# A change to a kernel

A Trainium2 kernel in Tile. Each change is traced through the code before it is run; then its result is given, and at the end why.

## The inputs

From the reference program:

~~~python
D_MODEL = 1024
BATCH = 1
SEQ = 1024
DEPTH = 1
GRID_W = 64
CTX_LEN = 256
N_MIXERS = 2
M_HEADS = 4
M_DV = D_MODEL // M_HEADS
M_DK = M_DV // 2
M_CHUNK = 128
M_PROJ = 2 * M_HEADS * M_DK + 2 * M_HEADS * M_DV + 4 * M_HEADS
F_GROUPS = 8
F_GROUP_DIM = D_MODEL // F_GROUPS
FFN_DIM = 2816
CONV_W = 3
EPS = 1e-6
kernel_name = "hybrid_mlstm_fourier_dit_block"
_drawn_inputs = setup_inputs
def setup_inputs(seed: int = 0) -> dict:
    key = jax.random.key(seed)
    ks = jax.random.split(key, 24)
    D, F = D_MODEL, FFN_DIM
    NA = (DEPTH + N_MIXERS - 1) // N_MIXERS
    NB = DEPTH // N_MIXERS
    nrm = jax.random.normal
    x = nrm(ks[0], (BATCH, SEQ, D), jnp.float32)
    c = nrm(ks[1], (BATCH, D), jnp.float32)
    ctx = nrm(ks[2], (BATCH, CTX_LEN, D), jnp.float32)
    c_ctx = nrm(ks[3], (D,), jnp.float32)
    ada_w = nrm(ks[4], (DEPTH, D, 6 * D), jnp.float32) * D ** -0.5
    ada_b = 0.02 * nrm(ks[5], (DEPTH, 6 * D), jnp.float32)
    pre_mix_g = 1.0 + 0.05 * nrm(ks[6], (DEPTH, D), jnp.float32)
    post_mix_g = 1.0 + 0.05 * nrm(ks[7], (DEPTH, D), jnp.float32)
    pre_ffn_g = 1.0 + 0.05 * nrm(ks[8], (DEPTH, D), jnp.float32)
    post_ffn_g = 1.0 + 0.05 * nrm(ks[9], (DEPTH, D), jnp.float32)
    ffn_up_w = nrm(ks[10], (DEPTH, D, 2 * F), jnp.float32) * D ** -0.5
    ffn_conv_w = nrm(ks[11], (DEPTH, CONV_W, F), jnp.float32) * CONV_W ** -0.5
    ffn_conv_b = 0.02 * nrm(ks[12], (DEPTH, F), jnp.float32)
    ffn_down_w = nrm(ks[13], (DEPTH, F, D), jnp.float32) * F ** -0.5
    m_in_w = nrm(ks[14], (NA, D, M_PROJ), jnp.float32) * D ** -0.5
    lin_b = 0.02 * nrm(ks[15], (NA, M_PROJ - 4 * M_HEADS), jnp.float32)
    f_base = jnp.linspace(3.0, 6.0, M_HEADS, dtype=jnp.float32)
    gn = 0.1 * nrm(ks[16], (NA, 4, M_HEADS), jnp.float32)
    gate_b = gn + jnp.stack([jnp.zeros_like(f_base), f_base, jnp.zeros_like(f_base), f_base])[None]
    m_in_b = jnp.concatenate([lin_b, gate_b.reshape(NA, 4 * M_HEADS)], axis=-1)
    m_norm_g = 1.0 + 0.05 * nrm(ks[17], (NA, M_HEADS * M_DV), jnp.float32)
    m_out_w = nrm(ks[18], (NA, M_HEADS * M_DV, D), jnp.float32) * (M_HEADS * M_DV) ** -0.5
    f_out_w = nrm(ks[19], (NB, D, D), jnp.float32) * D ** -0.5
    f_out_b = 0.02 * nrm(ks[20], (NB, D), jnp.float32)
    return {"x": x, "c": c, "ctx": ctx, "c_ctx": c_ctx,
            "ada_w": ada_w, "ada_b": ada_b,
            "pre_mix_g": pre_mix_g, "post_mix_g": post_mix_g,
            "pre_ffn_g": pre_ffn_g, "post_ffn_g": post_ffn_g,
            "ffn_up_w": ffn_up_w, "ffn_conv_w": ffn_conv_w, "ffn_conv_b": ffn_conv_b,
            "ffn_down_w": ffn_down_w,
            "m_in_w": m_in_w, "m_in_b": m_in_b, "m_norm_g": m_norm_g, "m_out_w": m_out_w,
            "f_out_w": f_out_w, "f_out_b": f_out_b}
def setup_inputs(seed=0):
    import zlib
    import numpy as np
    out = dict(_drawn_inputs(seed))
    spreads = {}
    factors = {'ffn_conv_b': 7.751}
    for name, (base, spread) in spreads.items():
        noise = np.random.default_rng([zlib.crc32(name.encode()), seed]).standard_normal(out[name].shape)
        drawn = base * np.exp(spread * noise) if base else spread * noise
        out[name] = __import__('jax').numpy.asarray(drawn.astype(out[name].dtype))
    for name, factor in factors.items():
        out[name] = (out[name] * factor).astype(out[name].dtype)
    return out
~~~

## The kernel

This version passes the check below. Parts that the changes do not touch are left out, as marked.

~~~python
from contextlib import ExitStack
import concourse.bass as bass
import concourse.tile as tile
from concourse import bass_utils, mybir
from concourse.masks import make_identity
from concourse._compat import with_exitstack
F32 = mybir.dt.float32
F32R = mybir.dt.float32r
AF = mybir.ActivationFunctionType
ALU = mybir.AluOpType
AX = mybir.AxisListType
P = 128
D = 1024
T = 1024
TC = 256
H = 4
DK = 128
DV = 256
VA = DV + 2
F = 2816
KT = D // P
NF = F // P
NCH = T // P
NJ = NCH + 2
GW = 64
EPS = 1e-6
NEG = -1.0e30
U_Q, U_K, U_O = 0, 4, 8
U_V = 16
U_OUT = U_V + 6
U_UP = U_OUT + 8
U_DN = U_UP + 2 * NF
N_UNITS = U_DN + NF
C_ADAB = 0
C_QB, C_KB, C_OB = 48, 52, 56
C_NG = 64
C_PREMIX, C_POSTMIX, C_PREFFN, C_POSTFFN = 72, 80, 88, 96
C_CW = 104
C_CB = C_CW + 3 * NF
N_COLS = C_CB + NF
@with_exitstack
def kernel_body(
# ... lines 43 to 53 stand in the diff
):
# ... lines 55 to 61 stand in the diff
    PS = psum.tile([P, 8, 512], F32, name="PS")
    O_QKV = (0, 4884)
    O_CB = O_QKV[1] + 4884
# ... lines 65 to 77 stand in the diff
    make_identity(nc, ident)
    ones = const.tile([P, 1], F32, name="ones")
    dve.memset(ones, 1.0)
    mhalf = const.tile([P, 4], F32, name="mhalf")
    dve.memset(mhalf, -0.5)
    cols = const.tile([P, N_COLS], F32, name="cols")
    nc.sync.dma_start(cols, cols_in)
    mask = const.tile([P, 2, P], F32, name="mask")
    dve.memset(mask, 0.0)
    pool.affine_select(mask[:, 0], mask[:, 0], pattern=[[1, P]], compare_op=ALU.is_ge,
                       fill=NEG, base=0, channel_multiplier=-1)
    pool.affine_select(mask[:, 1], mask[:, 1], pattern=[[-1, P]], compare_op=ALU.is_ge,
                       fill=NEG, base=0, channel_multiplier=1)
    qkb = const.tile([P, 4], F32, name="qkb")
    KS = DK ** -0.5
    dve.tensor_scalar(qkb, cols[:, C_KB:C_KB + 4], KS, None, op0=ALU.mult)
    A1 = const.tile([P, 2, KT], F32, name="A1")
    B1 = const.tile([P, 2, KT], F32, name="B1")
    A2 = const.tile([P, KT], F32, name="A2")
    B2 = const.tile([P, KT], F32, name="B2")
# ... lines 98 to 124 stand in the diff
        pe.matmul(o, lh, rl, start=False, stop=False)
        pe.matmul(o, ll, rh, start=False, stop=last)
    def mtile_k(bank, un, kt, t0, n, first, last):
        hi, lo = un
        mm3(PS[:, bank, :n],
            (hi[:, kt * P:(kt + 1) * P], lo[:, kt * P:(kt + 1) * P]),
            (xT(kt, 0, t0, n), xT(kt, 1, t0, n)), first, last)
    def q_ap(h, t0, n):
        o = O_QKV[h % 2]
        return a(o + t0, n)
    def k_ap(h, t0, n):
        o = O_QKV[h % 2] + 1024
        return a(o + t0, n)
    def v_ap(h):
        o = O_QKV[h % 2] + 2304
        return a(o, NJ * VA).rearrange("p (c v) -> p c v", v=VA)
    def evac_q(h, bank, t0, n):
# ... lines 142 to 169 stand in the diff
        s = accs[:, 0:1] if which == 0 else accs[:, 2:3]
        t = accs[:, 1:2] if which == 0 else accs[:, 3:4]
        ada_unit(2 * kt, which, s)
        ada_unit(2 * kt + 1, which, t)
        dve.scalar_tensor_tensor(s, s, cols[:, C_ADAB + 2 * kt:C_ADAB + 2 * kt + 1], ones,
# ... lines 175 to 206 stand in the diff
        return acc_i[0]
    B_TR, B_S, B_NUM, B_DC = 3, 4, 5, 7
    GT = const.tile([P, NJ, 16], F32, name="GT")
# ... lines 210 to 216 stand in the diff
    def v_chunk(h, vu, n, c):
        bank = acc_bank()
        for kt in range(KT):
            (hi, lo), o = vu[kt]
            mm3(PS[:, bank, :n],
                (xT(kt, 0, c * P, P), xT(kt, 1, c * P, P)),
                (hi[:, o:o + n], lo[:, o:o + n]), kt == 0, kt == KT - 1)
        dve.tensor_tensor(v_ap(h)[:, c, 0:DV], PS[:, bank, :DV], vb[:, :DV], op=ALU.add)
        if h == 0:
            j = c - 8 if c >= 8 else c + 2
            dve.tensor_tensor(GT[:, j], PS[:, bank, DV:272], vb[:, DV:272], op=ALU.add)
    def load_vb(h):
        nc.sync.dma_start(vb[:, :DV], vbias_in[:, h * DV:(h + 1) * DV].broadcast_to([P, DV]))
# ... lines 230 to 248 stand in the diff
            if not rest:
                return
            u = rest.pop(0)
            i = u - 16
            ada_unit(u, 0, accs[:, 4 + i:5 + i])
            if not rest:
                b = cols[:, C_ADAB + 16:C_ADAB + 48]
                r = accs[:, 4:36]
                dve.tensor_tensor(r, r, b, op=ALU.add)
                dve.tensor_copy(B2, accs[:, 4:12])
                dve.scalar_tensor_tensor(A2, accs[:, 12:20], 1.0, cols[:, C_PREFFN:C_PREFFN + KT],
# ... lines 260 to 275 stand in the diff
    a_t = const.tile([P, P], F32, name="a_t")
    def g4(t):
        return t.rearrange("p (d r) -> p d r", d=2)[:, :, :40].rearrange("p d (h j) -> p d h j", h=4)
    gtmp = [O_BC + i * P for i in range(14)]
    cum = a(gtmp[0], 2 * P).rearrange("p (d t) -> p d t", d=2)
    dve.tensor_scalar(cum, mask, 1.0, None, op0=ALU.add)
    dve.tensor_scalar(cum, cum, 0.0, None, op0=ALU.max)
    LI, FF, E1, LF, BB, ML, MM, CMR, CMT, Z1, Z2 = [a(o, P) for o in gtmp[2:13]]
    for t in (LI, FF, u_t):
        dve.memset(t, 0.0)
    for t, o in ((LI, 0), (FF, 4)):
        g = g4(t)
        dve.tensor_copy(g[:, 0], GT[:, :, o:o + 4].rearrange("p j h -> p h j"))
        dve.tensor_copy(g[:, 1, :, 0:2], GT[:, 1::-1, 8 + o:12 + o].rearrange("p j h -> p h j"))
        dve.tensor_copy(g[:, 1, :, 2:], GT[:, 9:1:-1, 8 + o:12 + o].rearrange("p j h -> p h j"))
    dve.scalar_tensor_tensor(E1, FF, -1.0, FF, op0=ALU.mult, op1=ALU.min)
    act.activation(E1, E1, AF.Exp)
    act.activation(E1, E1, AF.Ln, bias=1.0)
    dve.scalar_tensor_tensor(LF, FF, 0.0, E1, op0=ALU.min, op1=ALU.subtract)
    gb = PS[:, B_TR]
    for d in range(2):
        pe.matmul(gb[:, d * 64:(d + 1) * 64], cum[:, d], LF[:, d * 64:(d + 1) * 64], start=True, stop=True)
    pe.matmul(gb[:, 128:256], ones.broadcast_to([P, P]), LF, start=True, stop=True)
    dve.tensor_copy(BB, gb[:, 0:128])
    dve.tensor_copy(Z1, gb[:, 128:256])
    dve.tensor_tensor(u_t, LI, BB, op=ALU.subtract)
    pe.transpose(gb[:, 0:128], u_t, ident)
# ... lines 303 to 309 left out
    pe.transpose(gb[:, 0:128], CMR, ident)
    pe.matmul(gb[:, 128:256], cml.broadcast_to([P, P]), ident, start=True, stop=True)
    dve.tensor_copy(CMT, gb[:, 0:128])
    dve.tensor_copy(E1, gb[:, 128:256])
    dve.tensor_scalar(g4(E1)[:, :, :, 0], g4(E1)[:, :, :, 0], 0.0, None, op0=ALU.max)
    dve.memset(LF, 0.0)
    dve.memset(g4(LF)[:, :, :, 0], NEG)
    dve.tensor_copy(g4(LF)[:, 0, :, 1:], g4(Z1)[:, 0, :, :9])
    dve.tensor_copy(g4(LF)[:, 1, :, 1:], g4(Z1)[:, 1, :, :9])
    dve.tensor_tensor_scan(ML, LF, E1, 0.0, op0=ALU.add, op1=ALU.max)
    dve.memset(MM, 0.0)
    for d in range(2):
        dve.tensor_tensor(g4(MM)[:, d, :, 1:], g4(ML)[:, d, :, :9], g4(Z1)[:, d, :, :9], op=ALU.add)
    dve.tensor_tensor(a_t, MM, ML, op=ALU.subtract)
    dve.tensor_tensor(ws_t, u_t, ML, op=ALU.subtract)
    dve.tensor_tensor(CMT, CMT, MM, op=ALU.max)
    dve.tensor_tensor(Z1, MM, CMT, op=ALU.subtract)
    dve.scalar_tensor_tensor(fl_t, BB, -1.0, CMT, op0=ALU.mult, op1=ALU.subtract)
    act.activation(a_t, a_t, AF.Exp)
    act.activation(ws_t, ws_t, AF.Exp)
    act.activation(fl_t, fl_t, AF.Exp)
    act.activation(Z1, Z1, AF.Exp)
    pe.transpose(gb[:, 0:128], CMT, ident)
    pe.transpose(gb[:, 128:256], Z1, ident)
    mw = a(O_BC + 2048, 2 * P)
# ... lines 335 to 343 stand in the diff
            c = j + 8 if j < 2 else j - 2
        else:
            c = 9 - j
        ctr[0] += 1
        kp = wk(1024 + (ctr[0] % 3) * P, P)
        col = 64 * d + 10 * h + j
        pe.transpose(PS[:, B_TR, :P], k_ap(h, c * P, P), ident)
        act.activation(kp, PS[:, B_TR, :P], AF.Copy, scale=ws_t[:, col:col + 1])
        pe.matmul(PS[:, B_DC, :257], kp, v_ap(h)[:, c, :257], start=True, stop=True)
        if src is None:
            dve.tensor_copy(dst, PS[:, B_DC, :257])
        else:
            dve.scalar_tensor_tensor(dst, src, a_t[:, col:col + 1], PS[:, B_DC, :257],
                                     op0=ALU.mult, op1=ALU.add)
    def cb(i):
        return a(O_CB + i * VA, 257)
    def cf(i):
        return a(O_CF + (i % 2) * VA, 257)
    bci = [0]
    def mlstm(h):
        bc = []
        for half in range(2):
            o = O_BC + (bci[0] % 2) * 2048
            bci[0] += 1
            t = a(o, 2048).rearrange("p (d j m t) -> p d j m t", d=2, j=4, m=2)
            bc.append(t)
        def load_bc(half):
            t = bc[half]
            for d in range(2):
                j0 = (2 + 4 * half) if d == 0 else (6 - 4 * half)
                r0 = 64 * d + 10 * h + j0
# ... lines 375 to 386 stand in the diff
        for j in range(2, 9):
            i = 9 - j
            state_step(h, 1, j, cb(i), cb(i - 1))
        state_step(h, 0, 0, None, cf(0))
        state_step(h, 0, 1, cf(0), cf(1))
        load_bc(1)
        for i in range(NCH):
            half, sl = i // 4, i % 4
            t = bc[half]
            slots = (sl, 3 - sl)
            cst = (cf(i + 1), cb(i))
            E = wk((i % 2) * 512, 256).rearrange("p (d t) -> p d t", d=2)
            sT = wk((i % 2) * 512 + 256, 256).rearrange("p (d t) -> p d t", d=2)
            colj = (10 * h + 2 + i, 64 + 10 * h + 9 - i)
            pe.matmul(PS[:, B_S, :P], k_ap(h, i * P, P), q_ap(h, i * P, P), start=True, stop=True)
            for d in range(2):
                act.activation(E[:, d], t[:, d, slots[d], 0], AF.Exp, bias=u_t[:, colj[d]:colj[d] + 1])
            dve.tensor_tensor(sT, E, PS[:, B_S:B_S + 1, :P].broadcast_to([P, 2, P]), op=ALU.mult)
            for d in range(2):
                pe.matmul(PS[:, B_NUM + d, :257], t[:, d, slots[d], 1], cst[d], start=True, stop=False)
            for d in range(2):
                pe.matmul(PS[:, B_NUM + d, :257], sT[:, d], v_ap(h)[:, i, :257], start=False, stop=True)
            if i < NCH - 1:
                state_step(h, 0, 2 + i, cf(i + 1), cf(i))
            den = PS[:, B_NUM:B_NUM + 2, 256]
            r = st[:, 32 + 4 * (i % 2):34 + 4 * (i % 2)]
            step = colj[1] - colj[0]
# ... lines 414 to 463 stand in the diff
        for c in range(2):
            for j in range(4):
                ct = 4 * c + j
# ... lines 467 to 569 stand in the diff
        return aTs[f][:, lo]
    pair = [0]
    def ffn_up(f):
        bg = (pair[0] % 4) * 2
        pair[0] += 1
        for s, b in ((0, bg), (1, bg + 1)):
            hi, lo = unit(w[U_UP + 2 * f + s])
            for kt in range(KT):
                mm3(PS[:, b], (hi[:, kt * P:(kt + 1) * P], lo[:, kt * P:(kt + 1) * P]),
                    (x2(kt, 0), x2(kt, 1)), kt == 0, kt == KT - 1)
        gc = FB[:, f % 2]
        cw = [cols[:, C_CW + t * NF + f:C_CW + t * NF + f + 1] for t in range(3)]
        act.activation(gc, PS[:, bg], AF.Identity, scale=cw[1], bias=cols[:, C_CB + f:C_CB + f + 1])
        g3 = PS[:, bg].rearrange("p (r t) -> p r t", t=GW)
        c3 = gc.rearrange("p (r t) -> p r t", t=GW)
        dve.scalar_tensor_tensor(c3[:, :, 1:], g3[:, :, :GW - 1], cw[0], c3[:, :, 1:], op0=ALU.mult, op1=ALU.add)
        dve.scalar_tensor_tensor(c3[:, :, :GW - 1], g3[:, :, 1:], cw[2], c3[:, :, :GW - 1], op0=ALU.mult, op1=ALU.add)
        act.activation(gc, gc, AF.Silu)
        af = FB[:, 2 + f % 2]
        dve.tensor_tensor(af, gc, PS[:, bg + 1], op=ALU.mult)
        split(aT(f, 0), aT(f, 1), af)
    for half in range(2):
# ... lines 592 to 608 stand in the diff
    wi = g["m_in_w"][0]
    bi = g["m_in_b"][0]
    def col(v):
        return v.reshape(-1, P).T
    def mt(m):
        return m.reshape(KT, P, P).transpose(1, 0, 2).reshape(P, KT * P)
    units = []
    for base, n in ((0, 4), (512, 4), (2048, 8)):
        for i in range(n):
            units.append(mt(wi[:, base + i * P:base + (i + 1) * P]))
    for h in range(1, H):
        for hf in range(2):
            m = wi[hf * 512:(hf + 1) * 512, 1024 + h * DV:1024 + (h + 1) * DV]
            units.append(m.reshape(4, P, DV).transpose(1, 0, 2).reshape(P, 1024))
    def ku(m):
        return m.reshape(2, P, 512).transpose(1, 0, 2).reshape(P, 1024)
    wo = g["m_out_w"][0]
    for ch in range(2):
        for k in range(4):
            units.append(ku(wo[k * 256:(k + 1) * 256, ch * 512:(ch + 1) * 512]))
    up = g["ffn_up_w"][0]
    for f in range(NF):
        units.append(mt(up[:, F + f * P:F + (f + 1) * P]))
        units.append(mt(up[:, f * P:(f + 1) * P]))
    dn = g["ffn_down_w"][0]
    for ch in range(2):
# ... lines 635 to 640 stand in the diff
    for i, (k0, k1) in enumerate(((0, 3), (3, 6), (6, 8))):
        wv0[i, :, :(k1 - k0) * 272] = wv[k0:k1].transpose(1, 0, 2).reshape(P, -1)
    aw = g["ada_w"][0].T.reshape(6, KT, P, D)
    ab = g["ada_b"][0].reshape(6, KT, P)
    order = []
    for kt in range(KT):
        order += [(1, kt), (0, kt)]
    for part in (3, 4, 2, 5):
        order += [(part, kt) for kt in range(KT)]
    ada = np.stack([aw[p_, k] for p_, k in order])
    adab = np.stack([ab[p_, k] for p_, k in order], axis=1)
    cw = g["ffn_conv_w"][0]
    cols = np.concatenate(
        [adab, col(bi[0:512]), col(bi[512:1024]), col(bi[2048:3072]), col(g["m_norm_g"][0]),
         col(g["pre_mix_g"][0]), col(g["post_mix_g"][0]), col(g["pre_ffn_g"][0]), col(g["post_ffn_g"][0]),
# ... lines 656 to 666 stand in the diff
    import concourse.tile as _tile
    from concourse import mybir as _mybir
    from concourse.bass_utils import run_bass_kernel_spmd as _run
    packed = _pack(inputs)
    nc = _bacc.Bacc("TRN2", target_bir_lowering=False, num_devices=1)
    arrays, args = {}, []
    for name in _ARGS:
        v = _np.ascontiguousarray(packed[name])
        arrays[f"in_{name}_dram"] = v
        args.append(nc.dram_tensor(f"in_{name}_dram", v.shape, _mybir.dt.from_np(v.dtype), kind="ExternalInput").ap())
    args.append(nc.dram_tensor("out_0_dram", (T, D), F32, kind="ExternalOutput").ap())
    with _tile.TileContext(nc) as tc:
        kernel_body(tc, *args)
    r = _run(nc, [arrays], core_ids=[0])
    got = r.results[0]["out_0_dram"]
    return got.reshape(1, T, D)
~~~

## The check

Each version is built for the chip and then run in the instruction-level simulator with its race detector on. The run must end, and the outputs must be finite and agree with the reference within bounds. A version can fail by a data race, a semaphore race, a deadlock, NaN or inf, wrong values, a read of memory that it has not written, or a refusal by the build. The simulator fills memory that was never written with NaN and refuses most reads of bytes that still belong to an earlier tile. Tile gives a tile its slot at its first write; tiles of one tag take their slots in the order in which the code first writes them, while other ready work may be reordered; a deadlock over slots is found when the kernel is built.

## Change 1, to the kernel above

~~~diff
--- before.py
+++ after.py
@@ -43,11 +43,15 @@
     ctx: ExitStack,
     tc: tile.TileContext,
     x: bass.AP,
+    x_perm: bass.AP,
+    xT_in: bass.AP,
     ctx_in: bass.AP,
+    ctxT_in: bass.AP,
     crow: bass.AP,
     ada: bass.AP,
     cols_in: bass.AP,
     vbias_in: bass.AP,
+    wp0: bass.AP,
     wv0: bass.AP,
     w: bass.AP,
     out: bass.AP,
@@ -55,7 +59,7 @@
     nc = tc.nc
     pe, act, dve, pool = nc.tensor, nc.scalar, nc.vector, nc.gpsimd
     const = ctx.enter_context(tc.tile_pool(name="const", bufs=1))
-    wraw = ctx.enter_context(tc.tile_pool(name="wraw", bufs=4))
+    wraw = ctx.enter_context(tc.tile_pool(name="wraw", bufs=3))
     whl = ctx.enter_context(tc.tile_pool(name="whl", bufs=3))
     psum = ctx.enter_context(tc.tile_pool(name="psum", bufs=1, space=bass.MemoryType.PSUM))
     dram = ctx.enter_context(tc.tile_pool(name="dram", bufs=1, space=bass.MemoryType.DRAM))
@@ -65,13 +69,14 @@
     O_CF = O_CB + NCH * VA
     O_BC = O_CF + 2 * VA
     O_WK = O_BC + 2 * 2048
-    N_MIX = O_WK + 3328
+    N_MIX = O_WK + 4736
     mixer = ExitStack()
-    xpool = ExitStack()
+    left = ExitStack()
     MIX = mixer.enter_context(
         tc.tile_pool(name="mix", bufs=1, side="right", reuse_waits="tile")).tile([P, N_MIX], F32, name="MIX")
-    XT = xpool.enter_context(
-        tc.tile_pool(name="xt", bufs=1, side="left", reuse_waits="tile")).tile([P, KT * 2560], F32R, name="XT")
+    lpool = left.enter_context(tc.tile_pool(name="lpool", bufs=1, side="left", reuse_waits="tile"))
+    XT = [lpool.tile([P, KT, 2, 512], F32R, name=f"XT{i}", tag=f"half{i}") for i in range(2)]
+    XTC = lpool.tile([P, KT, 2, 256], F32R, name="XTC", tag="ctx")
     def a(off, n):
         return MIX[:, off:off + n]
     ident = const.tile([P, P], F32, name="ident")
@@ -98,27 +103,29 @@
     G12 = const.tile([P, 2, KT], F32, name="G12")
     accs = const.tile([P, 64], F32, name="accs")
     st = const.tile([P, 64], F32, name="st")
-    hsp = dram.tile([T, D], F32, name="hsp")
+    hsp = dram.tile([2, D, 512], F32, name="hsp")
     osp = dram.tile([KT, 2, P, 512], F32, name="osp")
-    x1sp = dram.tile([T, D], F32, name="x1sp")
+    x1sp = dram.tile([2, 4, P, D], F32, name="x1sp")
+    x2sp = dram.tile([2, D, 512], F32, name="x2sp")
     mwsp = dram.tile([P, 2 * P], F32, name="mwsp")
     def load_raw(src, n=1024):
         raw = wraw.tile([P, 1024], F32, name="raw")
         nc.sync.dma_start(raw[:, :n], src)
         return raw
-    def unit(src, n=1024):
+    def unit(src, n=1024, eng=dve):
         raw = load_raw(src, n)
         hi = whl.tile([P, 1024], F32R, name="whi")
         lo = whl.tile([P, 1024], F32R, name="wlo")
         act.copy(hi[:, :n], raw[:, :n])
-        dve.tensor_tensor(lo[:, :n], raw[:, :n], hi.bitcast(F32)[:, :n], op=ALU.subtract)
+        eng.tensor_tensor(lo[:, :n], raw[:, :n], hi.bitcast(F32)[:, :n], op=ALU.subtract)
         return hi, lo
     def xT(kt, lo, t0, n):
-        o = kt * 2560 + lo * 1280 + t0
-        return XT[:, o:o + n]
-    def split(dst_hi, dst_lo, src):
+        if t0 >= T:
+            return XTC[:, kt, lo, t0 - T:t0 - T + n]
+        return XT[t0 // 512][:, kt, lo, t0 % 512:t0 % 512 + n]
+    def split(dst_hi, dst_lo, src, eng=dve):
         act.copy(dst_hi, src)
-        dve.tensor_tensor(dst_lo, src, dst_hi.bitcast(F32), op=ALU.subtract)
+        eng.tensor_tensor(dst_lo, src, dst_hi.bitcast(F32), op=ALU.subtract)
     def mm3(o, lhs, rhs, first, last):
         (lh, ll), (rh, rl) = lhs, rhs
         pe.matmul(o, lh, rh, start=first, stop=False)
@@ -142,28 +149,45 @@
         act.activation(q_ap(h, t0, n), PS[:, bank, :n], AF.Identity, bias=cols[:, C_QB + h:C_QB + h + 1])
     def evac_k(h, bank, t0, n):
         act.activation(k_ap(h, t0, n), PS[:, bank, :n], AF.Identity, bias=qkb[:, h:h + 1], scale=KS)
-    O_SILX = O_WK + 2304
+    O_V0 = O_QKV[0] + 2304
     O_V1 = O_QKV[1] + 2304
-    O_SILC = O_V1 + 1024
-    O_XN = O_CB
-    sil = [a(O_SILX, 1024), a(O_SILC, 1024)]
+    sil = [a(O_WK + 3712, 1024), a(O_V1, 1024)]
+    RS = a(O_WK, T + TC)
+    crow_sb = [a(O_QKV[0] + i * 1024, 1024)[0:1] for i in range(2)]
+    onesrow = const.tile([1, P], F32, name="onesrow")
+    dve.memset(onesrow, 1.0)
     for i in range(2):
-        nc.sync.dma_start(sil[i], crow[i:i + 1].broadcast_to([P, 1024]))
-    for i in range(2):
-        act.activation(sil[i], sil[i], AF.Silu)
-    def xn(i):
-        return a(O_XN + i * 1024, 1024)
+        nc.sync.dma_start(crow_sb[i], crow[i:i + 1])
+        act.activation(crow_sb[i], crow_sb[i], AF.Silu)
+    def bcast_sil(i, bank):
+        for c in range(2):
+            sl = slice(c * 512, (c + 1) * 512)
+            pe.matmul(PS[:, bank + c], onesrow, crow_sb[i][:, sl], start=True, stop=True)
+            act.copy(sil[i][:, sl], PS[:, bank + c])
+    bcast_sil(0, 4)
+    bcast_sil(1, 4)
     def rstd_of(dst, ssum, n, width=1):
         dve.tensor_scalar(dst, ssum, 1.0 / n, EPS, op0=ALU.mult, op1=ALU.add)
         pool.tensor_tensor(dst, dst, mhalf[:, :width], op=ALU.pow)
-    junk_p = O_V1
-    def norm_tile(slot, src, s):
-        nc.sync.dma_start(xn(slot), src)
-        act.activation(a(junk_p, 1024), xn(slot), AF.Square, accum_out=st[:, s:s + 1])
-        rstd_of(st[:, s:s + 1], st[:, s:s + 1], D)
-        dve.tensor_scalar(xn(slot), xn(slot), st[:, s:s + 1], None, op0=ALU.mult)
+    def stat(i, src):
+        xs = a(x_slots[i], 1024)
+        nc.sync.dma_start(xs, src)
+        act.activation(xs, xs, AF.Square, accum_out=st[:, i:i + 1])
+        rstd_of(st[:, i:i + 1], st[:, i:i + 1], D)
+    def stat_rows(s0, n, bank):
+        for i in range(n):
+            pe.matmul(PS[:, bank, i * P:(i + 1) * P], st[:, s0 + i:s0 + i + 1].broadcast_to([P, P]), ident,
+                      start=True, stop=True)
+        act.copy(RS[:, s0 * P:(s0 + n) * P], PS[:, bank, :n * P])
+    ada_i = [0]
+    ada_slots = []
     def ada_unit(u, which, dst):
-        raw = load_raw(ada[u])
+        if ada_slots:
+            ada_i[0] += 1
+            raw = a(ada_slots[ada_i[0] % len(ada_slots)], 1024)
+            nc.sync.dma_start(raw, ada[u])
+        else:
+            raw = load_raw(ada[u])
         dve.scalar_tensor_tensor(raw, raw, 1.0, sil[which], op0=ALU.mult, op1=ALU.mult,
                                  accum_out=dst)
     def ada_mix(kt, which):
@@ -175,32 +199,46 @@
                                  op0=ALU.add, op1=ALU.add)
         dve.tensor_tensor(A1[:, which, kt:kt + 1], s, cols[:, C_PREMIX + kt:C_PREMIX + kt + 1], op=ALU.mult)
         dve.tensor_tensor(B1[:, which, kt:kt + 1], t, cols[:, C_ADAB + 2 * kt + 1:C_ADAB + 2 * kt + 2], op=ALU.add)
-    for i in range(NCH):
-        norm_tile(i, x[i * P:(i + 1) * P, :], i)
-    def make_xT(kt, which, half, bank, tmp):
-        n, t0, base = (512, half * 512, half * 4) if which == 0 else (256, 1024, 0)
-        for j in range(n // P):
-            pe.transpose(PS[:, bank, j * P:(j + 1) * P], xn(base + j)[:, kt * P:(kt + 1) * P], ident)
-        tm = a(tmp, n)
-        act.activation(tm, PS[:, bank, :n], AF.Identity, scale=A1[:, which, kt:kt + 1], bias=B1[:, which, kt:kt + 1])
-        split(xT(kt, 0, t0, n), xT(kt, 1, t0, n), tm)
-    first_units = []
+    xs_i = [0]
+    def make_xT(kt, which, t0, n, src, slots):
+        xs_i[0] += 1
+        xt = a(slots[xs_i[0] % len(slots)], n)
+        nc.sync.dma_start(xt, src)
+        dve.scalar_tensor_tensor(xt, xt, A1[:, which, kt:kt + 1], RS[:, t0:t0 + n], op0=ALU.mult, op1=ALU.mult)
+        tm = a(O_WK + T + TC + (xs_i[0] % 2) * 512, n)
+        act.activation(tm, xt, AF.Identity, bias=B1[:, which, kt:kt + 1])
+        split(xT(kt, 0, t0, n), xT(kt, 1, t0, n), tm, pool)
+    oi = [0]
+    def evac_o(ft, off=3712):
+        def f(bank, t0, n):
+            oi[0] += 1
+            ob = a(O_WK + off + (oi[0] % 2) * 512, 512)
+            act.activation(ob.rearrange("p (q c r) -> p c q r", q=4, c=4),
+                           PS[:, bank].rearrange("p (c q r) -> p c q r", c=4, q=4),
+                           AF.Identity, bias=cols[:, C_OB + ft:C_OB + ft + 1])
+            act.dma_start(osp[ft, t0 // 512], ob)
+        return f
+    x_slots = [O_CB, O_CB + 1024, O_WK + 2688, O_WK + 1408,
+               O_CB, O_CB + 1024, O_BC, O_BC + 1024, O_BC + 2048, O_BC + 3072]
+    ada_slots[:] = [O_BC, O_BC + 1024, O_BC + 2048, O_BC + 3072]
+    ada_mix(0, 0)
+    for i in range(4):
+        stat(i, x[i * P:(i + 1) * P, :])
+    stat_rows(0, 4, 7)
     for kt in range(KT):
-        ada_mix(kt, 0)
-        if kt < 3:
-            first_units.append(unit(w[(U_Q, U_K, U_Q + 1)[kt]]))
-        for half in range(2):
-            make_xT(kt, 0, half, 6 + half, O_V1 + half * 512)
-        if kt < 2:
-            continue
-        for kk in ([0, 1, 2] if kt == 2 else [kt]):
-            for ui in range(3):
-                for half in range(2):
-                    mtile_k(2 * ui + half, first_units[ui], kk, half * 512, 512, kk == 0, kk == KT - 1)
-    for half in range(2):
-        evac_q(0, half, half * 512, 512)
-        evac_k(0, 2 + half, half * 512, 512)
-        evac_q(1, 4 + half, half * 512, 512)
+        if kt:
+            ada_mix(kt, 0)
+        make_xT(kt, 0, 0, 512, xT_in[kt, :, 0:512], [O_V0 + i * 512 for i in range(3)])
+        hi, lo = unit(wp0[kt])
+        for m in range(8):
+            mm3(PS[:, m], (hi[:, m * P:(m + 1) * P], lo[:, m * P:(m + 1) * P]),
+                (xT(kt, 0, 0, 512), xT(kt, 1, 0, 512)), kt == 0, kt == KT - 1)
+    evac_q(0, 0, 0, 512)
+    evac_k(0, 1, 0, 512)
+    evac_q(1, 2, 0, 512)
+    evac_k(1, 3, 0, 512)
+    for m in range(4):
+        evac_o(m, 2688)(4 + m, 0, 512)
     acc_i = [0]
     def acc_bank():
         acc_i[0] = (acc_i[0] + 1) % 3
@@ -210,7 +248,7 @@
     vb = const.tile([P, 272], F32, name="vb")
     def v_units(h):
         if h == 0:
-            us = [unit(wv0[0][:, :816], 816), unit(wv0[1][:, :816], 816), unit(wv0[2][:, :544], 544)]
+            us = [unit(wv0[0][:, :816], 816), unit(wv0[1][:, :816], 816, pool), unit(wv0[2][:, :544], 544, pool)]
             return [(us[kt // 3], (kt % 3) * 272) for kt in range(KT)], 272
         us = [unit(w[U_V + 2 * (h - 1)]), unit(w[U_V + 2 * (h - 1) + 1])]
         return [(us[kt // 4], (kt % 4) * 256) for kt in range(KT)], 256
@@ -230,19 +268,6 @@
         if h == 0:
             nc.sync.dma_start(vb[:, DV:272], vbias_in[:, D:D + 16].broadcast_to([P, 16]))
         dve.memset(v_ap(h)[:, :, DV:VA], 1.0)
-    load_vb(0)
-    vu0, nv0 = v_units(0)
-    for c in range(4):
-        v_chunk(0, vu0, nv0, c)
-    for i in range(2):
-        norm_tile(i, ctx_in[i * P:(i + 1) * P, :], 8 + i)
-    for c in range(4, NCH):
-        v_chunk(0, vu0, nv0, c)
-    for kt in range(KT):
-        ada_mix(kt, 1)
-        make_xT(kt, 1, 0, 6 + kt % 2, O_V1 + (kt % 2) * 512)
-    for c in (8, 9):
-        v_chunk(0, vu0, nv0, c)
     rest = list(range(16, 48))
     def ada_rest(n):
         for _ in range(n):
@@ -260,16 +285,49 @@
                                          op0=ALU.add, op1=ALU.mult)
                 dve.tensor_tensor(G12[:, 0], accs[:, 20:28], cols[:, C_POSTMIX:C_POSTMIX + KT], op=ALU.mult)
                 dve.tensor_tensor(G12[:, 1], accs[:, 28:36], cols[:, C_POSTFFN:C_POSTFFN + KT], op=ALU.mult)
-    def mtile(idx, evac, blocks):
-        un = unit(w[idx])
+    def mtile(idx, evac, blocks, eng=dve):
+        un = unit(w[idx], 1024, eng)
         for t0, n in blocks:
             bank = acc_bank()
             for kt in range(KT):
                 mtile_k(bank, un, kt, t0, n, kt == 0, kt == KT - 1)
             evac(bank, t0, n)
     LAT = [(0, 512), (512, 512)]
+    LAT0 = [(0, 512)]
+    LAT1 = [(512, 512)]
+    YT, HS = [], []
     CTX = [(1024, 256)]
-    mtile(U_K, lambda b, t0, n: evac_k(0, b, t0, n), CTX)
+    v1_slots = [O_V1 + 1024 + i * 512 for i in range(3)]
+    mtile(U_O + 4, evac_o(4, 2688), LAT0, pool)
+    mtile(U_O + 5, evac_o(5, 2688), LAT0, pool)
+    mtile(U_O + 6, evac_o(6, 2688), LAT0, pool)
+    mtile(U_O + 7, evac_o(7, 2688), LAT0, pool)
+    for i in range(4, 8):
+        stat(i, x[i * P:(i + 1) * P, :])
+    pass
+    load_vb(0)
+    pass
+    stat_rows(4, 4, B_TR)
+    for kt in range(KT):
+        make_xT(kt, 0, 512, 512, xT_in[kt, :, 512:1024], v1_slots)
+    pass
+    vu0, nv0 = v_units(0)
+    for c in range(4):
+        v_chunk(0, vu0, nv0, c)
+    for i in range(2):
+        stat(8 + i, ctx_in[i * P:(i + 1) * P, :])
+    for c in range(4, NCH):
+        v_chunk(0, vu0, nv0, c)
+    stat_rows(8, 2, B_TR)
+    mtile(U_Q, lambda b, t0, n: evac_q(0, b, t0, n), LAT1, pool)
+    for kt in range(KT):
+        ada_mix(kt, 1)
+        make_xT(kt, 1, 1024, 256, ctxT_in[kt], v1_slots)
+    vu0, nv0 = v_units(0)
+    for c in (8, 9):
+        v_chunk(0, vu0, nv0, c)
+    mtile(U_K, lambda b, t0, n: evac_k(0, b, t0, n), LAT1 + CTX, pool)
+    ada_slots.clear()
     u_t = const.tile([P, P], F32, name="u_t")
     ws_t = const.tile([P, P], F32, name="ws_t")
     fl_t = const.tile([P, P], F32, name="fl_t")
@@ -335,9 +393,12 @@
     dve.tensor_scalar(mw[:, 0:128], gb[:, 0:128], -1.0, None, op0=ALU.mult)
     dve.tensor_copy(mw[:, 128:256], gb[:, 128:256])
     pool.dma_start(mwsp, mw)
-    hss = const.tile([P, NCH, H], F32, name="hss")
+    hss = const.tile([P, H, NCH], F32, name="hss")
     def wk(o, n):
         return a(O_WK + o, n)
+    def hbuf(g):
+        return wk(1408 + (g % 5) * 256, 256)
+    HT = wk(2688, 1024).rearrange("p (b c r) -> p b c r", b=8, c=4)
     ctr = [0]
     def state_step(h, d, j, src, dst):
         if d == 0:
@@ -375,12 +436,12 @@
                 src = mwsp[r0:r0 + 4].rearrange("(o r) m -> o (r m)", o=1).broadcast_to([P, 1024])
                 nc.sync.dma_start(t[:, d].rearrange("p j m t -> p (j m t)"), src)
             for d in range(2):
-                pool.tensor_tensor(t[:, d, :, 0], t[:, d, :, 0],
+                dve.tensor_tensor(t[:, d, :, 0], t[:, d, :, 0],
                                    mask[:, d:d + 1].broadcast_to([P, 4, P]), op=ALU.add)
                 qv = q_ap(h, half * 512, 512).rearrange("p (c t) -> p c t", c=4)
                 if d == 1:
                     qv = qv[:, ::-1]
-                pool.tensor_tensor(t[:, d, :, 1], t[:, d, :, 1], qv, op=ALU.mult)
+                dve.tensor_tensor(t[:, d, :, 1], t[:, d, :, 1], qv, op=ALU.mult)
         load_bc(0)
         state_step(h, 1, 0, None, cf(0))
         state_step(h, 1, 1, cf(0), cb(7))
@@ -414,50 +475,65 @@
             dve.tensor_tensor(r, den, fl_t[:, colj[0]:colj[1] + 1:step], op=ALU.max)
             dve.scalar_tensor_tensor(r, den, -1.0, r, op0=ALU.mult, op1=ALU.max)
             dve.reciprocal(r, r)
-            hb = wk(1408 + (i % 3) * 256, 256)
+            hb = hbuf(h * NCH + i)
             act.activation(hb, PS[:, B_NUM, :256], AF.Copy, scale=r[:, 0:1])
             dve.scalar_tensor_tensor(hb, PS[:, B_NUM + 1, :256], r[:, 1:2], hb, op0=ALU.mult, op1=ALU.add)
-            act.activation(E.rearrange("p d t -> p (d t)"), hb, AF.Square, accum_out=hss[:, i, h:h + 1])
-            pool.dma_start(hsp[i * P:(i + 1) * P, h * DV:(h + 1) * DV], hb)
-    oi = [0]
-    def evac_o(ft):
-        def f(bank, t0, n):
-            oi[0] += 1
-            ob = wk(2304 + (oi[0] % 2) * 512, 512)
-            act.activation(ob, PS[:, bank], AF.Identity, bias=cols[:, C_OB + ft:C_OB + ft + 1])
-            pool.dma_start(osp[ft, t0 // 512], ob)
-        return f
+            act.activation(E.rearrange("p d t -> p (d t)"), hb, AF.Square, accum_out=hss[:, h, i:i + 1])
+            if sl == 3:
+                s = hss[:, h, i - 3:i + 1]
+                rstd_of(s, s, DV, 4)
+                for c in range(4):
+                    hb = hbuf(h * NCH + i - 3 + c)
+                    dve.tensor_scalar(hb, hb, s[:, c:c + 1], None, op0=ALU.mult)
+                    dve.transpose(HT[:, :, c], hb)
+            if sl == 3:
+                for q in range(4):
+                    dst = hsp[half, h * DV:(h + 1) * DV, q * P:(q + 1) * P]
+                    act.dma_start(dst.rearrange("(b f) t -> f b t", f=32),
+                                   HT[q * 32:(q + 1) * 32].rearrange("p b c r -> p b (c r)"))
     def proj(h):
         if h > 1:
             mtile(U_Q + h, lambda b, t0, n: evac_q(h, b, t0, n), LAT)
-            ada_rest(2)
-        mtile(U_K + h, lambda b, t0, n: evac_k(h, b, t0, n), LAT + CTX)
-        ada_rest(8)
+        else:
+            mtile(U_Q + h, lambda b, t0, n: evac_q(h, b, t0, n), LAT1)
+        ada_rest(2 if h > 1 else 0)
+        mtile(U_K + h, lambda b, t0, n: evac_k(h, b, t0, n), (LAT if h > 1 else LAT1) + CTX)
+        ada_rest(2)
         load_vb(h)
         vu, nv = v_units(h)
         for c in range(10):
             v_chunk(h, vu, nv, c)
-            ada_rest(3)
+            ada_rest(1)
     for h in range(H):
         mlstm(h)
         if h < H - 1:
             proj(h + 1)
         else:
+            YT.append(lpool.tile([P, KT, 2, 512], F32R, name="YT0", tag="half0"))
+            HS.append(lpool.tile([P, 2, 2, 2, 512], F32, name="HS", tag="ctx"))
             for ft in range(KT):
-                mtile(U_O + ft, evac_o(ft), LAT)
+                mtile(U_O + ft, evac_o(ft), LAT1)
+    def yT(half, ft, lo):
+        return YT[half][:, ft, lo]
+    def make_yT(half):
+        for f2 in range(KT // 2):
+            hn, sg = HS[0][:, f2 % 2, 0], HS[0][:, f2 % 2, 1]
+            nc.sync.dma_start(hn, hsp[half, f2 * 256:(f2 + 1) * 256].rearrange("(e p) t -> p e t", p=P))
+            nc.sync.dma_start(sg, osp[2 * f2:2 * f2 + 2, half].rearrange("e p t -> p e t"))
+            act.activation(sg, sg, AF.Sigmoid)
+            for e in range(2):
+                ft = 2 * f2 + e
+                dve.scalar_tensor_tensor(hn[:, e], hn[:, e], cols[:, C_NG + ft:C_NG + ft + 1], sg[:, e],
+                                         op0=ALU.mult, op1=ALU.mult)
+                split(yT(half, ft, 0), yT(half, ft, 1), hn[:, e])
+    make_yT(0)
+    YT.append(lpool.tile([P, KT, 2, 512], F32R, name="YT1", tag="half1"))
     mixer.close()
-    xpool.close()
-    mout = ExitStack()
-    ypool = mout.enter_context(tc.tile_pool(name="ypool", bufs=1, side="left", reuse_waits="tile"))
-    YT = ypool.tile([P, 2 * KT * 1024], F32R, name="YT")
-    HN = ypool.tile([P, 4, 512], F32, name="HN")
-    SG = ypool.tile([P, 2, 512], F32, name="SG")
-    YF = ypool.tile([P, 2, 512], F32, name="YF")
-    G1 = ypool.tile([P, D], F32, name="G1")
     fpool = ctx.enter_context(tc.tile_pool(name="fpool", bufs=1, side="right", reuse_waits="tile"))
     YB = fpool.tile([P, 4, D], F32, name="YB")
     XL = fpool.tile([P, 2, D], F32, name="XL")
     FB = fpool.tile([P, 4, 512], F32, name="FB")
+    G1 = fpool.tile([P, D], F32, name="G1")
     G2 = fpool.tile([P, D], F32, name="G2")
     X2 = fpool.tile([P, KT * 1024], F32R, name="X2")
     for g, o in ((0, G1), (1, G2)):
@@ -467,103 +543,84 @@
                 pe.matmul(PS[:, 4 + c, j * P:(j + 1) * P], G12[:, g, ct:ct + 1].broadcast_to([P, P]), ident,
                           start=True, stop=True)
             act.copy(o[:, c * 512:(c + 1) * 512], PS[:, 4 + c])
-    def yT(half, ft, lo):
-        o = half * 8192 + ft * 1024 + lo * 512
-        return YT[:, o:o + 512]
     def yb(i):
         return YB[:, i]
-    hrs = const.tile([P, NCH, H], F32, name="hrs")
-    sg_i = [0]
-    def make_yT(half):
-        for q in range(4):
-            i = half * 4 + q
-            rstd_of(hrs[:, i], hss[:, i], DV, 4)
-        for fh in range(2):
-            tiles = []
-            for q in range(4):
-                i = half * 4 + q
-                t = HN[:, q]
-                nc.sync.dma_start(t, hsp[i * P:(i + 1) * P, fh * 512:(fh + 1) * 512])
-                for hh in range(2):
-                    h = fh * 2 + hh
-                    dve.tensor_scalar(t[:, hh * DV:(hh + 1) * DV], t[:, hh * DV:(hh + 1) * DV],
-                                      hrs[:, i, h:h + 1], None, op0=ALU.mult)
-                tiles.append(t)
-            for f4 in range(4):
-                ft = fh * 4 + f4
-                sg_i[0] += 1
-                sg = SG[:, sg_i[0] % 2]
-                nc.sync.dma_start(sg, osp[ft, half])
-                act.activation(sg, sg, AF.Sigmoid)
-                bank = 4 + sg_i[0] % 4
+    def out_gemm(units, nk, lhs, ss, grow, finish, last=False):
+        nu = nk // 2
+        def block(un, k0, q, ch):
+            hi, lo = un
+            for kk in range(2):
+                k = k0 + kk
+                mm3(PS[:, 4 * ch + q], (lhs(k, 0)[:, q * P:(q + 1) * P], lhs(k, 1)[:, q * P:(q + 1) * P]),
+                    (hi[:, kk * 512:(kk + 1) * 512], lo[:, kk * 512:(kk + 1) * 512]), k == 0, k == nk - 1)
+        for ch in range(2):
+            tail = 3 if (last and ch == 1) else 0
+            for u in range(nu - tail):
+                un = unit(w[units + ch * nu + u])
                 for q in range(4):
-                    pe.transpose(PS[:, bank, q * P:(q + 1) * P], tiles[q][:, f4 * P:(f4 + 1) * P], ident)
-                yf = YF[:, sg_i[0] % 2]
-                dve.scalar_tensor_tensor(yf, PS[:, bank], cols[:, C_NG + ft:C_NG + ft + 1], sg,
-                                         op0=ALU.mult, op1=ALU.mult)
-                split(yT(half, ft, 0), yT(half, ft, 1), yf)
-    def out_gemm(units, nk, kper, lhs, ss, after):
-        for ch in range(2):
-            for k0 in range(0, nk, kper):
-                hi, lo = unit(w[units + (ch * nk + k0) // kper])
-                for kk in range(kper):
-                    k = k0 + kk
-                    for q in range(4):
-                        mm3(PS[:, 4 * ch + q],
-                            (lhs(k, 0)[:, q * P:(q + 1) * P], lhs(k, 1)[:, q * P:(q + 1) * P]),
-                            (hi[:, kk * 512:(kk + 1) * 512], lo[:, kk * 512:(kk + 1) * 512]),
-                            k == 0, k == nk - 1)
+                    block(un, 2 * u, q, ch)
+            if tail:
+                uns = [unit(w[units + ch * nu + u]) for u in range(nu - tail, nu)]
+                for q in range(4):
+                    for i, un in enumerate(uns):
+                        block(un, 2 * (nu - tail + i), q, ch)
+                    finish(q)
+            elif ch == 1:
+                for q in range(4):
+                    finish(q)
             if ch == 0:
                 for q in range(4):
                     act.activation(yb(q)[:, 512:], PS[:, q], AF.Square, accum_out=ss[:, q:q + 1])
-                    dve.tensor_copy(yb(q)[:, :512], PS[:, q])
-            after(ch)
-    def post_norm(ss, grow, res, finish):
-        for q in range(4):
-            xl = XL[:, q % 2]
-            nc.sync.dma_start(xl, res(q))
-            act.activation(yb(q)[:, 512:], PS[:, 4 + q], AF.Square, accum_out=ss[:, 4 + q:5 + q])
-            s = ss[:, q:q + 1]
-            dve.tensor_tensor(s, s, ss[:, 4 + q:5 + q], op=ALU.add)
-            rstd_of(s, s, D)
-            dve.scalar_tensor_tensor(yb(q)[:, 512:], PS[:, 4 + q], s, grow[:, 512:], op0=ALU.mult, op1=ALU.mult)
-            dve.scalar_tensor_tensor(yb(q)[:, :512], yb(q)[:, :512], s, grow[:, :512], op0=ALU.mult, op1=ALU.mult)
-            dve.tensor_tensor(yb(q), yb(q), xl, op=ALU.add)
-            finish(q)
+                    dve.tensor_scalar(ss[:, q:q + 1], ss[:, q:q + 1], D * EPS, None, op0=ALU.add)
+                    dve.tensor_tensor(yb(q)[:, :512], PS[:, q], grow[:, :512], op=ALU.mult)
+    def post_norm(q, ss, grow, res):
+        xl = XL[:, q % 2]
+        res(xl)
+        act.activation(yb(q)[:, 512:], PS[:, 4 + q], AF.Square, accum_out=ss[:, 4 + q:5 + q])
+        s = ss[:, 4 + q:5 + q]
+        dve.tensor_scalar(s, s, ss[:, q:q + 1], 1.0 / D, op0=ALU.add, op1=ALU.mult)
+        pool.tensor_tensor(s, s, mhalf[:, 0:1], op=ALU.pow)
+        dve.scalar_tensor_tensor(yb(q)[:, 512:], PS[:, 4 + q], s, grow[:, 512:], op0=ALU.mult, op1=ALU.mult)
+        dve.scalar_tensor_tensor(yb(q)[:, :512], yb(q)[:, :512], s, xl[:, :512], op0=ALU.mult, op1=ALU.add)
+        dve.tensor_tensor(yb(q)[:, 512:], yb(q)[:, 512:], xl[:, 512:], op=ALU.add)
     ss_m = const.tile([P, 8], F32, name="ss_m")
     rs2 = const.tile([P, NCH], F32, name="rs2")
     def x2(kt, lo):
         o = kt * 1024 + lo * 512
         return X2[:, o:o + 512]
-    def scale_rows(q, i):
-        dve.tensor_scalar(yb(q), yb(q), rs2[:, i:i + 1], None, op0=ALU.mult)
-    def make_xT2():
-        for kt in range(KT):
-            bank = 4 + kt % 4
-            for q in range(4):
-                pe.transpose(PS[:, bank, q * P:(q + 1) * P], yb(q)[:, kt * P:(kt + 1) * P], ident)
-            tm = FB[:, kt % 2]
-            act.activation(tm, PS[:, bank], AF.Identity, scale=A2[:, kt:kt + 1], bias=B2[:, kt:kt + 1])
-            split(x2(kt, 0), x2(kt, 1), tm)
+    def make_xT2(half):
+        for k2 in range(KT // 2):
+            t = FB[:, 2 * (k2 % 2):2 * (k2 % 2) + 2]
+            nc.sync.dma_start(t, x2sp[half, k2 * 256:(k2 + 1) * 256].rearrange("(e p) t -> p e t", p=P))
+            for e in range(2):
+                kt = 2 * k2 + e
+                act.activation(t[:, e], t[:, e], AF.Identity, scale=A2[:, kt:kt + 1], bias=B2[:, kt:kt + 1])
+                split(x2(kt, 0), x2(kt, 1), t[:, e], pool if half == 0 else dve)
+    stage = []
     def mixer_out(half):
         def finish(q):
+            if not stage:
+                stage.append(lpool.tile([P, 32, 4, 32], F32, name="TS", tag="half0"))
+            TS = stage[0]
+            post_norm(q, ss_m, G1, lambda t: nc.sync.dma_start(t, x_perm[half, q]))
             i = half * 4 + q
-            pool.dma_start(x1sp[i * P:(i + 1) * P], yb(q))
-            act.activation(FB[:, 2:4].rearrange("p a b -> p (a b)"), yb(q), AF.Square, accum_out=rs2[:, i:i + 1])
+            pool.dma_start(x1sp[half, q], yb(q))
+            xn = HS[0][:, q % 2].rearrange("p a b t -> p (a b t)")[:, :1024]
+            act.activation(xn, yb(q), AF.Square, accum_out=rs2[:, i:i + 1])
             rstd_of(rs2[:, i:i + 1], rs2[:, i:i + 1], D)
-            if half == 0:
-                scale_rows(q, i)
-        def after(ch):
-            if ch == 1:
-                post_norm(ss_m, G1, lambda q: x[(half * 4 + q) * P:(half * 4 + q + 1) * P], finish)
-                if half == 0:
-                    make_xT2()
-        out_gemm(U_OUT, KT, 2, lambda k, lo: yT(half, k, lo), ss_m, after)
-    make_yT(0)
+            act.activation(xn, yb(q), AF.Copy, scale=rs2[:, i:i + 1])
+            dve.transpose(TS[:, :, q], xn)
+            if q == 3:
+                for c in range(4):
+                    dst = x2sp[half, :, c * P:(c + 1) * P]
+                    act.dma_start(dst.rearrange("(b f) t -> f b t", f=32),
+                                  TS[c * 32:(c + 1) * 32].rearrange("p b q r -> p b (q r)"))
+        out_gemm(U_OUT, KT, lambda k, lo: yT(half, k, lo), ss_m, G1, finish)
     make_yT(1)
     mixer_out(0)
+    make_xT2(0)
     mixer_out(1)
-    mout.close()
+    left.close()
     apool = ctx.enter_context(tc.tile_pool(name="apool", bufs=1, side="left", reuse_waits="tile"))
     aTs = [apool.tile([P, 2, 512], F32R, name=f"aT{f}") for f in range(NF)]
     def aT(f, lo):
@@ -592,17 +649,15 @@
         for f in range(NF):
             ffn_up(f)
         if half == 0:
-            for q in range(4):
-                nc.sync.dma_start(yb(q), x1sp[(4 + q) * P:(5 + q) * P])
-                scale_rows(q, 4 + q)
-            make_xT2()
+            make_xT2(1)
         def finish(q, half=half):
             i = half * 4 + q
+            def res(t):
+                for k in range(4):
+                    nc.sync.dma_start(t[k * 32:(k + 1) * 32], x1sp[half, k, q * 32:(q + 1) * 32])
+            post_norm(q, ss_m, G2, res)
             pool.dma_start(out[i * P:(i + 1) * P], yb(q))
-        def after(ch, half=half, finish=finish):
-            if ch == 1:
-                post_norm(ss_m, G2, lambda q: x1sp[(half * 4 + q) * P:(half * 4 + q + 1) * P], finish)
-        out_gemm(U_DN, NF, 2, aT, ss_m, after)
+        out_gemm(U_DN, NF, aT, ss_m, G2, finish, last=half == 1)
 def _pack(inp):
     import numpy as np
     g = {k: np.asarray(v) for k, v in inp.items()}
@@ -635,6 +690,8 @@
         for k in range(NF // 2):
             units.append(ku(dn[k * 256:(k + 1) * 256, ch * 512:(ch + 1) * 512]))
     w = np.stack(units)
+    wp0 = np.concatenate([wi[:, 0:128], wi[:, 512:640], wi[:, 128:256], wi[:, 640:768], wi[:, 2048:2560]],
+                         axis=1).reshape(KT, P, 1024)
     wv = np.concatenate([wi[:, 1024:1024 + DV], wi[:, 3072:3088]], axis=1)
     wv = wv.reshape(KT, P, 272)
     wv0 = np.zeros((3, P, 816), np.float32)
@@ -656,11 +713,14 @@
          col(cw[0]), col(cw[1]), col(cw[2]), col(g["ffn_conv_b"][0])], axis=1)
     vbias = np.concatenate([bi[1024:2048], bi[3072:3088]])[None]
     return {
-        "x": g["x"][0], "ctx_in": g["ctx"][0],
+        "x": g["x"][0],
+        "x_perm": g["x"][0].reshape(2, 4, 4, 32, D).transpose(0, 2, 1, 3, 4).reshape(2, 4, P, D),
+        "xT_in": g["x"][0].T.reshape(KT, P, T),
+        "ctx_in": g["ctx"][0], "ctxT_in": g["ctx"][0].T.reshape(KT, P, TC),
         "crow": np.stack([g["c"][0], g["c_ctx"]]),
-        "ada": ada, "cols_in": cols, "vbias_in": vbias, "wv0": wv0, "w": w,
+        "ada": ada, "cols_in": cols, "vbias_in": vbias, "wp0": wp0, "wv0": wv0, "w": w,
     }
-_ARGS = ["x", "ctx_in", "crow", "ada", "cols_in", "vbias_in", "wv0", "w"]
+_ARGS = ["x", "x_perm", "xT_in", "ctx_in", "ctxT_in", "crow", "ada", "cols_in", "vbias_in", "wp0", "wv0", "w"]
 def kernel(**inputs):
     import numpy as _np
     import concourse.bacc as _bacc
~~~

### Trace

1. Hunks in order.
 - New inputs `x_perm`, `xT_in`, `ctxT_in`, `wp0`. `wraw` 4 to 3.
 - `N_MIX` tail 3328 to 4736; `XT` becomes tags `half0`, `half1`, `ctx` in `lpool`.
 - DRAM scratch is reshaped, `x2sp` added; `unit`/`split` take an engine.
 - Prologue: `crow_sb`, `bcast_sil`, `stat`, `stat_rows`, slot-based `ada_unit`, new `make_xT`, an 8-bank `wp0` loop, `evac_o` moved.
 - V, Q, K and O work for head 0 is reordered.
 - mLSTM tail: `hss` axes swapped, `hbuf`, `HT`, transposed `hsp` stores; `load_bc` moves to DVE.
 - `YT`/`HS`/`TS` reuse the `lpool` tags; `out_gemm`, `post_norm`, `make_xT2` are rewritten; FFN residual gathers rows.

2. Does space hold? Usable bytes by the Trainium skill's SBUF page: 224 KiB minus 16 KiB, about 208 KiB. `lpool`: 2 × 32768 + 16384 = 81920. `N_MIX`: O_CB 9768, O_CF 11832, O_BC 12348, O_WK 16444, total 21180 floats, 84720 bytes. `wraw` 12288, `whl` 24576. Sum 203504, leaving about 9300. Const tiles, rounded to 32 bytes: ident 512, ones 32, mhalf 32, cols 768, mask 1024, qkb 32, A1/B1/A2/B2/G12 256, accs and st 512, onesrow 512, GT 640, vb 1088, four [P,P] 2048, hss 128, ss_m and rs2 64: 7648. Any const tile in the omitted lines has about 1.6 KiB. FFN phase: 36864 + 7.7 K + `apool` 90112 + `fpool` (16384+8192+8192+4096+4096+32768 = 73728) is about 208400. That fits. With `lpool` still open: about 200200.

3. MIX offsets are hand-made, so is live data overwritten? `sil[0]` is O_WK+3712..4736; `RS` O_WK+0..1280; `tm` 1280..2304; early `evac_o` 2688..3712; stat slots 1408..2432 and 2688..3712 are used only for i=2,3, before the first `make_xT`. `sil[1]` is 7188..8212, `v1_slots` 8212..9748, all inside head 1's V area, whose first write is `load_vb(1)`. Head 1's early q (4884..5396) and k (5908..6420) lie below 7188. `O_V0` slots 2304..3840 are finished before `load_vb(0)` memsets V columns. `crow_sb` 0..2048 is consumed by `bcast_sil` before `evac_q(0, 0, 0, 512)`. `O_CB+1024` ends at 11816, under 11832. No live bytes lost.

4. Does `sil[0]` survive until `ada_rest` ends? mLSTM uses `wk` up to 1024 (E, sT), 1408 (kp), 2688 (hbuf, 5×256), 3712 (HT). The default `evac_o` offset 3712 does hit `sil[0]`. Counts: proj(1) 0+2+10 = 12, proj(2) 2+2+10 = 14, proj(3) 14; 40 against 32 units. `rest` empties in proj(3), and default `evac_o` runs after `mlstm(3)`. The A2, B2 and G12 block runs too.

5. Statistics rows: `st[:, s0 + i:...].broadcast_to([P, P])` against `ident` gives st[n] on every row; start=True on four column ranges clears bits only, and no group stays open. `stat_rows(8, 2, B_TR)` fills RS[1024:1280], which the context call reads; `stat_rows(4, ...)` precedes the second-half `make_xT`. (x·A1)·RS + B1 is the old norm plus affine.

6. `wp0` loop, kt=0, 3, 7: eight banks each open one group with `kt == 0`, close at kt=7. Columns are q0, k0, q1, k1, O0..3; the evacuations are banks 0,1,2,3 and 4+m. Bank 7's `stat_rows` copy is an earlier access to the same PS tile, so Tile orders it. Coverage: head 0 adds Q LAT1 and K LAT1+CTX; head 1 in `proj(1)` the same; O4..7 LAT0 early; all eight LAT1 at the end. Every block appears once.

7. V units: three `whl` slots are held for c=0..7, then the Q unit, then `v_units(0)` is loaded anew before c=8,9. No handle is read after its slot has to be given up. In the tail of `out_gemm` three units are held and no fourth is asked for until the blocks are emitted. Slot order closes.

8. Token permutation. `evac_o` stores token c·128+q·32+r at q·128+c·32+r. `dve.transpose(HT[:, :, c], hb)` transposes 32×32 blocks, as the VectorE page states, so HT[q·32+f, b, c, r] is token (c,q,r), feature b·32+f. The store puts it at column q·128+c·32+r of `hsp`. Same order. `x_perm` transposes (half,c,q,r) to (half,q,c,r): agrees with output rows of block q. `TS[c·32+f, b, q, r]` is written to `x2sp` column c·128+q·32+r, natural order for the conv. The FFN residual, t[k·32..] from `x1sp[half, k, q * 32:...]`, is natural chunk q, sub-block k: right. The output is [P,8,32] where the source is [P,256]; element counts agree (256; 1024 for TS), and the skill does not say whether the builder wants equal ranks.

9. `hbuf`: at i=3 slots (h·8+0..3)%5 are four different ones, and i=4 takes the fifth. `hss[:, h, i - 3:i + 1]` is four wide, and `mhalf` has width 4. HT is rewritten at i=7 only after its stores, through Tile's tracking on MIX. All of `hsp` is written: 2 halves, 4 heads, 4 q.

10. Tag reuse. `YT0` replaces XT[0], last read in proj(3); the later O pass reads only XT[1], because it is LAT1. `YT1` replaces XT[1], first written in `make_yT(1)` after that pass. `HS` (16384 bytes) replaces XTC, last read in proj(3). `TS` (32·4·32·4 = 16384) takes `half0` inside `finish(0)` of half 0, which in `elif ch == 1` comes after every block reading YT0. Could the wait be circular? The `mixer_out(1)` matmuls read YT1 only; no.

11. `post_norm`: ss[q] gets +D·EPS, then (s + ss[q])/D = mean + EPS, pow −0.5. The first half holds PS·grow, then ·s + xl; the second PS·s·grow, then + xl. The value is the old one. Square's junk goes to yb[512:] before that half is written. Tail: nu=11, u=0..7, then k0=16,18,20; k=21 stops in each bank 4+q before `finish(q)`.

12. Operands: Pool's new `tensor_tensor` calls read raw, hi, tm or `t`, all SBUF; none names PS. In the changed lines DVE with two SBUF tensors starts at partition 0. `crow_sb` and `onesrow` are both one row at partition 0, K=1. Act-issued DMAs are plain copies with no cast. Each DVE op with a PS operand has only one.

13. `xn` in `mixer_out` writes HS after both `make_yT` calls have read it; x2sp half 1 is written in `mixer_out(1)` and read in `make_xT2(1)` after FFN half 0. X2 is overwritten once `ffn_up` for half 0 is done.

14. Weighing: no fault was followed to an end. The riskiest new access is `TS` landing on YT0's bytes; `elif ch == 1` puts its first write after the last read, and Tile's release orders it. The remaining doubts are the build's view of the rank-changing transposes and the narrow space total. A pass is forecast.

Verdict before the run: it passes the check (chance of passing: 83 in 100).

### Result

The version passed the check.

## Why change 1 passed

A near version deadlocked:

~~~text
DeadlockException: Deadlock detected!
Tile whi_801 (needed by I-803, InstTensorCopy from kernel.py::119) is waiting for a slot of tag 'whi' (without tag= or offset=, a tile's tag is its name) of pool 'whl' (bufs=3); all of that tag's slots are held by whi_503, whi_509, whi_515.
Tile raw_966 (needed by I-967, InstDMACopy from kernel.py::113) is waiting for a slot of tag 'raw' (without tag= or offset=, a tile's tag is its name) of pool 'wraw' (bufs=3); all of that tag's slots are held by raw_799, raw_854, raw_910.
Tile HS_3372 (needed by I-3630, InstDMACopy from kernel.py::520) is waiting for a slot of tag 'ctx' of pool 'lpool' (bufs=1); all of that tag's slots are held by XTC_79.
[cut]
~~~

From that version to this one:

~~~diff
--- before.py
+++ after.py
@@ -298,15 +298,21 @@
     YT, HS = [], []
     CTX = [(1024, 256)]
-    load_vb(0)
-    vu0, nv0 = v_units(0)
+    v1_slots = [O_V1 + 1024 + i * 512 for i in range(3)]
+    mtile(U_O + 4, evac_o(4, 2688), LAT0, pool)
+    mtile(U_O + 5, evac_o(5, 2688), LAT0, pool)
+    mtile(U_O + 6, evac_o(6, 2688), LAT0, pool)
+    mtile(U_O + 7, evac_o(7, 2688), LAT0, pool)
     for i in range(4, 8):
         stat(i, x[i * P:(i + 1) * P, :])
-    for c in range(4):
-        v_chunk(0, vu0, nv0, c)
+    pass
+    load_vb(0)
+    pass
     stat_rows(4, 4, B_TR)
-    v1_slots = [O_V1 + 1024 + i * 512 for i in range(3)]
     for kt in range(KT):
         make_xT(kt, 0, 512, 512, xT_in[kt, :, 512:1024], v1_slots)
     pass
+    vu0, nv0 = v_units(0)
+    for c in range(4):
+        v_chunk(0, vu0, nv0, c)
     for i in range(2):
         stat(8 + i, ctx_in[i * P:(i + 1) * P, :])
@@ -315,12 +321,8 @@
     stat_rows(8, 2, B_TR)
     mtile(U_Q, lambda b, t0, n: evac_q(0, b, t0, n), LAT1, pool)
-    pass
     for kt in range(KT):
-        if kt in (2, 4, 6, 7) and [4, 5, 6, 7]:
-            f = [4, 5, 6, 7][{2: 0, 4: 1, 6: 2, 7: 3}[kt]] if {2: 0, 4: 1, 6: 2, 7: 3}[kt] < 4 else None
-            if f is not None:
-                mtile(U_O + f, evac_o(f, 2688), LAT0, pool)
         ada_mix(kt, 1)
         make_xT(kt, 1, 1024, 256, ctxT_in[kt], v1_slots)
+    vu0, nv0 = v_units(0)
     for c in (8, 9):
         v_chunk(0, vu0, nv0, c)
~~~

The likeliest break was slot order in `whl`, which has `bufs=3`. `v_units(0)` takes three `whi`/`wlo` pairs, and they stay held until the last `v_chunk` that reads them.

In the near version one early call, `vu0, nv0 = v_units(0)`, served c=0 to 9. Between c=7 and c=8 that code also called `mtile(U_Q, ...)` and the `mtile(U_O + f, ...)` calls, and each needs a fourth `whi`. The message shows it: `whi_801` waits while `whi_503, whi_509, whi_515` hold all three slots. These three are likely the units of `v_units(0)`, and `whi_801` likely that of `U_Q`. Their release needs c=8 and 9, which the code writes after the waiting tile. The `raw` wait, and likely the `HS` wait on `XTC_79`, follow from that stall.

Here the O units come before `vu0, nv0 = v_units(0)`. `mtile(U_Q, ...)` still stands between c=7 and c=8, but the second `vu0, nv0 = v_units(0)` before `for c in (8, 9):` gives those chunks fresh tiles. The first three are then last read at c=7, so `U_Q` can take a slot. The rule, that tiles of one tag get slots in first-write order, is the statement of Tile under the heading of the check; the holders come from the message.

On a chip. No chip run of this version is shown, and a pass in the simulator leaves that open.

The trace in hindsight. The forecast was right. Step 7 decided it: three units held for c=0 to 7, then `U_Q`, then a fresh `v_units(0)`.

Step 11 holds at "u=0..7, then k0=16,18,20; k=21 stops": nu=11 and tail=3 give u=0..7 and k0=16, 18, 20. That tail runs only for `last` with ch 1, in the second FFN call; `mixer_out` has nu=4 and no tail.

Step 13 is wrong at "after FFN half 0": `make_xT2(1)` stands after the `ffn_up` loop of half 0 but before that half's `out_gemm(U_DN, ...)`. Its next sentence, that X2 is overwritten once `ffn_up` for half 0 is done, is right, and the order is still safe. Step 12's list of Pool operands leaves out `s` and `mhalf` of the new `pool.tensor_tensor(s, s, mhalf[:, 0:1], op=ALU.pow)` in `post_norm`; both are in SBUF, so its conclusion stands.

Step 10's order for `TS` and `YT0` holds. The result settles step 14's two doubts, the rank-changing transposes and the space total.

To carry over. When work is moved between the uses of tiles held from a small pool, count the tiles of that tag that must be live at once between the first and the last read of the held ones; if that exceeds `bufs` and the later reads depend on the requested tile's work, the held ones must be last read before the request, or `bufs` raised.
